# Storage order of the token-block sums in both feed-forward layers, with their producers and the seven-product matmuls that stream them

A Trainium2 kernel in raw Bass, reviewed for correctness before it was run.

## The reference

~~~python
import jax, jax.numpy as jnp
from jax import lax
import numpy as np
D_MODEL = 1024
BATCH = 1
SEQ = 512
DEPTH = 1
D_MIX = D_MODEL
GLA_WIDTH = D_MIX // 2
GLA_HEADS = 4
GLA_DV = GLA_WIDTH // GLA_HEADS
GLA_DK = GLA_DV // 2
GLA_KW = GLA_HEADS * GLA_DK
GLA_GATE_RANK = 16
GLA_TAU = 16.0
GLA_CHUNK = 64
ATT_WIDTH = D_MIX - GLA_WIDTH
ATT_HEADS = 8
ATT_HD = ATT_WIDTH // ATT_HEADS
ROT_DIM = ATT_HD // 4
ROPE_THETA = 500000.0
DILATED_PATTERNS = ((128, 1), (512, 4), (2048, 16))
ATT_BLOCK = 128
D_FF = 2816
EPS = 1e-6
IN_SIZES = (GLA_KW, GLA_KW, GLA_WIDTH, GLA_WIDTH, GLA_GATE_RANK, ATT_WIDTH, ATT_WIDTH, ATT_WIDTH)
D_IN = GLA_KW * 2 + GLA_WIDTH * 2 + GLA_GATE_RANK + ATT_WIDTH * 3
kernel_name = "hymba_gla_dilated_macaron_layer"
def rms_norm(x, g):
    xf = x.astype(jnp.float32)
    y = xf * lax.rsqrt(jnp.mean(xf * xf, axis=-1, keepdims=True) + EPS)
    return (y * g.astype(jnp.float32)).astype(x.dtype)
def swiglu(x, w1, w3, w2):
    return (jax.nn.silu(x @ w1) * (x @ w3)) @ w2
def rope_tables(positions):
    inv_freq = ROPE_THETA ** (-jnp.arange(0, ROT_DIM, 2, dtype=jnp.float32) / ROT_DIM)
    ang = positions.astype(jnp.float32)[..., None] * inv_freq
    return jnp.cos(ang)[:, :, None, :], jnp.sin(ang)[:, :, None, :]
def rope_partial(t, cos, sin):
    half = ROT_DIM // 2
    cos = cos.astype(t.dtype)
    sin = sin.astype(t.dtype)
    t1 = t[..., :half]
    t2 = t[..., half:ROT_DIM]
    return jnp.concatenate([t1 * cos - t2 * sin, t2 * cos + t1 * sin, t[..., ROT_DIM:]], axis=-1)
def gla_chunked(q, k, v, log_a):
    B, H, S, dk = q.shape
    dv = v.shape[-1]
    n = S // GLA_CHUNK
    def chunks(t):
        return t.astype(jnp.float32).reshape(B, H, n, GLA_CHUNK, t.shape[-1])
    q, k, v, g = chunks(q), chunks(k), chunks(v), chunks(log_a)
    b = jnp.cumsum(g, axis=3)
    b_last = b[:, :, :, -1:, :]
    q_dec = q * jnp.exp(b)
    k_inv = k * jnp.exp(-b)
    k_tail = k * jnp.exp(b_last - b)
    causal = jnp.tril(jnp.ones((GLA_CHUNK, GLA_CHUNK), dtype=bool))
    a = jnp.where(causal, jnp.einsum('bhnid,bhnjd->bhnij', q_dec, k_inv), 0.0)
    o_intra = jnp.einsum('bhnij,bhnje->bhnie', a, v)
    u = jnp.einsum('bhnjd,bhnje->bhnde', k_tail, v)
    decay = jnp.exp(b_last[:, :, :, 0, :])
    def step(state, inp):
        dec_c, u_c = inp
        return dec_c[..., None] * state + u_c, state
    init = jnp.zeros((B, H, dk, dv), jnp.float32)
    _, s_prev = lax.scan(step, init, (jnp.moveaxis(decay, 2, 0), jnp.moveaxis(u, 2, 0)))
    s_prev = jnp.moveaxis(s_prev, 0, 2)
    o_inter = jnp.einsum('bhnid,bhnde->bhnie', q_dec, s_prev)
    return (o_intra + o_inter).reshape(B, H, S, dv)
def dilated_branch(q, k, v, window, dilation):
    B, H, S, hd = q.shape
    L = S // dilation
    span = window // dilation
    nb = -(-L // ATT_BLOCK)
    Lp = nb * ATT_BLOCK
    def to_blocks(t):
        t = t.reshape(B, H, L, dilation, hd).transpose(0, 1, 3, 2, 4)
        t = jnp.pad(t, ((0, 0), (0, 0), (0, 0), (0, Lp - L), (0, 0)))
        return t.reshape(B, H, dilation, nb, ATT_BLOCK, hd)
    qb, kb, vb = to_blocks(q), to_blocks(k), to_blocks(v)
    shift = ((0, 0), (0, 0), (0, 0), (1, 0), (0, 0), (0, 0))
    kk = jnp.concatenate([jnp.pad(kb[:, :, :, :-1], shift), kb], axis=4)
    vv = jnp.concatenate([jnp.pad(vb[:, :, :, :-1], shift), vb], axis=4)
    s = jnp.einsum('bhrnqd,bhrnkd->bhrnqk', qb, kk).astype(jnp.float32)
    blk = jnp.arange(nb)[:, None, None]
    qi = jnp.arange(ATT_BLOCK)[None, :, None] + ATT_BLOCK
    ki = jnp.arange(2 * ATT_BLOCK)[None, None, :]
    dist = qi - ki
    mask = (dist >= 0) & (dist <= span) & (blk * ATT_BLOCK + ki - ATT_BLOCK >= 0)
    s = jnp.where(mask, s, -jnp.inf)
    m = jnp.max(s, axis=-1, keepdims=True)
    p = jnp.exp(s - m)
    den = jnp.sum(p, axis=-1, keepdims=True)
    o = jnp.einsum('bhrnqk,bhrnkd->bhrnqd', p.astype(v.dtype), vv).astype(jnp.float32) / den
    lse = (m + jnp.log(den))[..., 0]
    o = o.reshape(B, H, dilation, Lp, hd)[:, :, :, :L].transpose(0, 1, 3, 2, 4).reshape(B, H, S, hd)
    lse = lse.reshape(B, H, dilation, Lp)[:, :, :, :L].transpose(0, 1, 3, 2).reshape(B, H, S)
    return o, lse
def dilated_attention(q, k, v):
    outs, lses = [], []
    for window, dilation in DILATED_PATTERNS:
        o, lse = dilated_branch(q, k, v, window, dilation)
        outs.append(o)
        lses.append(lse)
    w = jax.nn.softmax(jnp.stack(lses, axis=0), axis=0)
    return jnp.sum(w[..., None] * jnp.stack(outs, axis=0), axis=0)
def setup_inputs(seed: int = 0) -> dict:
    key = jax.random.key(seed)
    ks = jax.random.split(key, 20)
    f32 = jnp.float32
    def nrm(k, shape, fan_in):
        return jax.random.normal(k, shape, f32) * (fan_in ** -0.5)
    def gain(k, shape):
        return 1.0 + 0.02 * jax.random.normal(k, shape, f32)
    x = jax.random.normal(ks[0], (BATCH, SEQ, D_MODEL), f32)
    positions = jnp.broadcast_to(jnp.arange(SEQ, dtype=jnp.int32)[None, :], (BATCH, SEQ))
    return {
        "x": x,
        "positions": positions,
        "ffn1_norm": gain(ks[1], (DEPTH, D_MODEL)),
        "ffn1_w1": nrm(ks[2], (DEPTH, D_MODEL, D_FF), D_MODEL),
        "ffn1_w3": nrm(ks[3], (DEPTH, D_MODEL, D_FF), D_MODEL),
        "ffn1_w2": nrm(ks[4], (DEPTH, D_FF, D_MODEL), D_FF),
        "mix_norm": gain(ks[5], (DEPTH, D_MODEL)),
        "w_in": nrm(ks[6], (DEPTH, D_MODEL, D_IN), D_MODEL),
        "gla_w_a2": nrm(ks[7], (DEPTH, GLA_GATE_RANK, GLA_KW), GLA_GATE_RANK),
        "gla_b_a": 0.01 * jax.random.normal(ks[8], (DEPTH, GLA_KW), f32),
        "gla_out_norm": gain(ks[9], (DEPTH, GLA_WIDTH)),
        "att_out_norm": gain(ks[10], (DEPTH, ATT_WIDTH)),
        "w_out": nrm(ks[11], (DEPTH, D_MIX, D_MODEL), D_MIX),
        "ffn2_norm": gain(ks[12], (DEPTH, D_MODEL)),
        "ffn2_w1": nrm(ks[13], (DEPTH, D_MODEL, D_FF), D_MODEL),
        "ffn2_w3": nrm(ks[14], (DEPTH, D_MODEL, D_FF), D_MODEL),
        "ffn2_w2": nrm(ks[15], (DEPTH, D_FF, D_MODEL), D_FF),
        "final_norm": gain(ks[16], (D_MODEL,)),
    }
def reference(x, positions, ffn1_norm, ffn1_w1, ffn1_w3, ffn1_w2, mix_norm, w_in, gla_w_a2, gla_b_a,
              gla_out_norm, att_out_norm, w_out, ffn2_norm, ffn2_w1, ffn2_w3, ffn2_w2, final_norm):
    B, S, _ = x.shape
    cos, sin = rope_tables(positions)
    offsets = []
    acc = 0
    for size in IN_SIZES[:-1]:
        acc += size
        offsets.append(acc)
    for l in range(DEPTH):
        x = x + 0.5 * swiglu(rms_norm(x, ffn1_norm[l]), ffn1_w1[l], ffn1_w3[l], ffn1_w2[l])
        h = rms_norm(x, mix_norm[l])
        proj = h @ w_in[l]
        gq, gk, gv, gr, ga, aq, ak, av = jnp.split(proj, offsets, axis=-1)
        def heads(t, nh):
            return t.reshape(B, S, nh, -1).transpose(0, 2, 1, 3)
        log_a = jax.nn.log_sigmoid((ga @ gla_w_a2[l] + gla_b_a[l]).astype(jnp.float32)) / GLA_TAU
        o_gla = gla_chunked(heads(gq, GLA_HEADS) * (GLA_DK ** -0.5), heads(gk, GLA_HEADS),
                            heads(gv, GLA_HEADS), heads(log_a, GLA_HEADS))
        o_gla = rms_norm(o_gla, gla_out_norm[l].reshape(GLA_HEADS, 1, GLA_DV))
        o_gla = o_gla.transpose(0, 2, 1, 3).reshape(B, S, GLA_WIDTH).astype(x.dtype) * jax.nn.silu(gr)
        q = rope_partial(aq.reshape(B, S, ATT_HEADS, ATT_HD), cos, sin) * (ATT_HD ** -0.5)
        k = rope_partial(ak.reshape(B, S, ATT_HEADS, ATT_HD), cos, sin)
        v = av.reshape(B, S, ATT_HEADS, ATT_HD)
        o_att = dilated_attention(q.transpose(0, 2, 1, 3), k.transpose(0, 2, 1, 3), v.transpose(0, 2, 1, 3))
        o_att = o_att.transpose(0, 2, 1, 3).reshape(B, S, ATT_WIDTH)
        o_att = rms_norm(o_att, att_out_norm[l]).astype(x.dtype)
        x = x + jnp.concatenate([o_gla, o_att], axis=-1) @ w_out[l]
        x = x + 0.5 * swiglu(rms_norm(x, ffn2_norm[l]), ffn2_w1[l], ffn2_w3[l], ffn2_w2[l])
    return rms_norm(x, final_norm)
_drawn_inputs = setup_inputs
def setup_inputs(seed=0):
    import zlib
    import numpy as np
    out = dict(_drawn_inputs(seed))
    spreads = {}
    factors = {'ffn1_norm': 4.655,
     'gla_b_a': 25.91,
     'gla_out_norm': 156.916,
     'att_out_norm': 87.273,
     'ffn2_norm': 25.359,
     'final_norm': 23.348}
    for name, (base, spread) in spreads.items():
        noise = np.random.default_rng([zlib.crc32(name.encode()), seed]).standard_normal(out[name].shape)
        drawn = base * np.exp(spread * noise) if base else spread * noise
        out[name] = __import__('jax').numpy.asarray(drawn.astype(out[name].dtype))
    for name, factor in factors.items():
        out[name] = (out[name] * factor).astype(out[name].dtype)
    return out
~~~

## The kernel before

This version passed the check below.

Parts that the change does not touch are left out, as marked.

~~~python
import math
from contextlib import ExitStack
import numpy as np
import concourse.bass as bass
from concourse import mybir
F32 = mybir.dt.float32
F32R = mybir.dt.float32r
I32 = mybir.dt.int32
U32 = mybir.dt.uint32
ALU = mybir.AluOpType
ACT = mybir.ActivationFunctionType
P = 128
D = 1024
S = 512
KC = D // P
ST = S // P
D_FF = 2816
FT = D_FF // P
PARTS = ((0, 12), (12, 22))
GLA_W, GLA_H, GLA_DV, GLA_DK, GLA_KW, GLA_RANK, CHUNK = 512, 4, 128, 64, 256, 16, 64
ATT_W, ATT_H, HD, ROT = 512, 8, 64, 16
NCH = S // CHUNK
EPS = 1e-6
THETA = 500000.0
PATTERNS = ((128, 1), (512, 4), (2048, 16))
GQ, GK, GV, GR, GA, AQ, AK, AV = 0, 256, 512, 1024, 1536, 1552, 2064, 2576
T_GQ, T_GK, T_GR, T_AQ, T_AK, T_GA = 0, 2, 4, 8, 9, 16
UP_W, A_W, V_W = 2 * D, 2 * D, 4 * S
FFN_UNITS = FT + 2 * KC
FFN_TILES = 2 * FT + 2 * KC
MIX_UNITS = 4 + 2 + 2 + 4 + 4
GA_COLS = 32
MIX_TILES = 1 + 16 + 8 + 8
BANK_CREDIT = 4
LAST_KC = PARTS[1][1] - PARTS[1][0]
LAST_UNITS, STAIR = LAST_KC // 2, 4
WARM = 9
FIRST_SQUARES = 3
SEVEN = {(0, 0): (5, 6, 7, 8, 9, 10, 11), (0, 12): tuple(range(10)), (2, 0): tuple(range(4, 12)),
         (2, 12): tuple(range(10))}
TOKEN_SUMS = {0: {1: (1,), 2: (2, 3)}, 2: {0: (1,), 1: (2, 3)}}
PAIRS = KC // 2
QUAD = 4 * P
B21_AT, B22_AT, B11_AT, B12_AT = 0, QUAD, 2 * QUAD, 3 * QUAD
UP_AT = {(0, 0): B11_AT, (0, 1): B12_AT, (1, 0): B21_AT, (1, 1): B22_AT}
G_FFN1, G_MIX, G_FFN2, G_FINAL, G_GLA, G_ATT, G_BA = 0, 8, 16, 24, 32, 36, 40
N_GAINS = 42
C_ID, C_ONE, C_FREQ, C_SGN, C_EPS = 0, 128, 256, 257, 258
N_CONST = 259
M_STRIP, M_TRI, M_SCAN = 0, 512, 1024
N_MASKS = 1536
ATT_TILES = ((0, 1), (2,), (3,))
PER_PAIR = len(ATT_TILES)
ATT_STEPS = PER_PAIR * ATT_H // 2
HALF = S // 2
PROB_BUFS = 3
MOVES = 16
MOVES_BEFORE = {2: range(0, 5), 3: range(5, 11), 4: range(11, MOVES)}
SHARED_FROM = 8
NORM = {0: 0, 2: 2}
OUT_BANKS = (0, 1, 4, 5, 2, 3, 6, 7)
LAST_BANKS = (4, 2, 3, 5, 0, 1, 6, 7)
OUT_GROUP = 4
TILE_STEPS = (0, 1, 2, 4, 5, 7)
HEAD_STEPS = (0, 0, 1, 1, 2, 3, 4, 4, 5, 6)
PART_STEPS = (7, 8, 10, 11, 12, 13, 13, 14)
MAGIC = 1.5 * 2.0 ** 23
TWO_PI = (6.28125, 0.00193500518798828125, 2 * math.pi - 6.28125 - 0.00193500518798828125)
SCORE_SCALE = HD ** -0.5
FAR = -1e30
def layer_program(nc, xw_dram, positions, gains_in, up1, down1, w_proj, w_ga, w_v, w_a2, w_o, up2, down2,
                  const_in, masks_in, final_gain, out):
    ctx = ExitStack()
    with ctx:
        def sb(name, shape, dt=F32, scope=ctx):
            return scope.enter_context(nc.sbuf_tensor(name, shape, dt))
        def sem(name):
            return ctx.enter_context(nc.semaphore(name))
# ... lines 79 to 116 left out
        snap_up = [masks[:, j * S:(j + 1) * S] for j in range(2)]
        gains = sb("gains", [P, N_GAINS, 1])
        credit = sb("credit", [P, 1])
        wa2 = sb("wa2", [P, GLA_KW])
        rstd = sb("rstd", [P, S])
        rstd_tok = sb("rstd_tok", [P, ST])
        nrm = sb("nrm", [P, 3, ST])
        sb("nrm_fill", [P, 8])
        sumsq = sb("sumsq", [P, S])
        square = sb("square", [P, S])
        rope_c = sb("rope_c", [P, S])
        rope_s = sb("rope_s", [P, S])
        ones_r = sb("ones_r", [P, P], F32R)
        ang, turn, part = rope_c, snap_up[0], snap_up[1]
        ident = const[:, C_ID:C_ID + P]
        ones = const[:, C_ONE:C_ONE + P]
        def ffn_memory(n):
            scope = ExitStack()
            gate = sb(f"gate{n}", [P, S], F32, scope)
            prod = sb(f"prod{n}", [P, S], F32, scope)
            above = ExitStack()
            sums = sb(f"tok_sums{n}", [P, PAIRS, 2, 4, S // 2], F32R, above)
            above.close()
            if n == 2:
                token = (sb("x_tok", [P, ST, D], F32, scope),
                         sb("tok_sq", [P, 2 * ST], F32, scope), sb("tok_ms", [P, ST], F32, scope),
                         sb("x_blocks", [P, ST, D], F32, scope))
            scope.close()
            tok_sums[n] = sums
            return (*hidden_mem[n], gate, prod), token if n == 2 else None
        tok_sums = {}
        ffn_mem = {1: ffn_memory(1)[0]}
        mix = ExitStack()
        gt.append([gt1_0, sb("gt1_1", [P, S], F32, mix)])
        gt.append([sb(f"gt2_{p}", [P, S], F32, mix) for p in range(2)])
        negm = sb("negm", [P, 4 * ATT_H], F32, mix)
        den = sb("den", [P, 4 * ATT_H], F32, mix)
        rden = sb("rden", [P, 4 * ATT_H], F32, mix)
        late = ExitStack()
        probs = [[sb(f"probs{j}_{e}", [P, S], F32, late) for e in range(2)] for j in range(PROB_BUFS)]
        probsT = [[sb(f"probsT{j}_{e}", [P, S], F32, late) for e in range(2)] for j in range(2)]
        o_hi = sb("o_hi", [P, 2, S], F32R, late)
        o_lo = sb("o_lo", [P, 2, S], F32R, late)
# ... lines 160 to 181 left out
        banks = ctx.enter_context(nc.psum_tensor("banks", [P, 8, S], F32))
# ... lines 183 to 322 left out
        U_LAST = 2 * FFN_UNITS + MIX_UNITS - KC
        N_UNITS = U_LAST + LAST_UNITS
        T_LAST = 2 * FFN_TILES + MIX_TILES - KC
# ... lines 326 to 336 left out
        def proj_col(w, k):
            return (w * KC + k) * P
        def by_half(tokens):
            return tokens.rearrange("p (a f) -> p a f", f=S // 2)
        def spare(lo, hi, step=1):
            return x[:, lo:hi:step, S:S + 2 * P]
        def sums_slot(s):
# ... lines 344 to 346 left out
        def sums_before(s):
            return [r for r in range(s) if sums_slot(r) == sums_slot(s)][-1:]
        def block_sum(s, lo, hi):
            return spare(lo, hi) if sums_slot(s) else block_sums[:, lo:hi, :]
        def last_bank(t, half):
# ... lines 352 to 409 left out
        def _(sp):
# ... lines 411 to 417 left out
            def load_blocks(u, src):
# ... lines 419 to 421 left out
                if sums_slot(s):
                    sp.wait_ge(sums_ready, PAIRS * (1 if u < U_MIX else 2))
                for row, at in ((0, B22_AT), (4, B11_AT)):
                    sp.dma_start(block_sum(s, row, row + 2), src[:, at:at + QUAD].rearrange("p (a f) -> p a f", f=2 * P)
# ... lines 426 to 526 left out
        def _(act):
            def split(u, i, size):
                act.wait_ge(w_in[u % 2], 16 * (u // 2 + 1) + 16 * i)
                nc.scalar.activation(w_hi[slot_of(u)][:, 0:size], raw[u % 2][:, 0:size], ACT.Copy).then_inc(w_round, 1)
            def round_raw(u, side):
                act.wait_ge(w_in[u % 2], 16 * (u // 2 + 1))
                hi = w_hi[(first_half[u] + side) % 2]
                if side == 0:
                    nc.scalar.activation(hi[:, 0:2 * QUAD], raw[u % 2][:, B11_AT:B11_AT + 2 * QUAD],
                                         ACT.Copy).then_inc(w_part_round, 1)
                else:
                    nc.scalar.activation(hi[:, 0:QUAD], raw[u % 2][:, B22_AT:B22_AT + QUAD], ACT.Copy)
            def round_sums(u, side):
# ... lines 540 to 543 left out
                nc.scalar.activation(hi[:, at:at + 2 * QUAD].rearrange("p (a f) -> p a f", f=2 * P),
                                     block_sum(s, 4 * side, 4 * side + 4), ACT.Copy).then_inc(w_round, 1)
            def round_half(m):
                u, side = halves[m]
# ... lines 548 to 552 left out
            def split_next(u, i, tiles):
                if isinstance(i, int):
                    u, i = u + 2 * i, 0
                    if split_count(u) + 1 < len(halves):
                        act.wait_ge(tile_done, tiles)
                        round_half(split_count(u) + 1)
                else:
                    act.wait_ge(tile_done, tiles)
                    split(u + 2, i, unit_size(u + 2))
            def round_h(layer, m, col):
# ... lines 563 to 571 left out
            def round_squares(n):
                if n:
                    act.wait_ge(sq_added, 9 * n)
                else:
                    act.wait_ge(first_sum, KC - 1)
                nc.scalar.activation(sum_halves[n][0], sumsq[:], ACT.Copy).then_inc(sq_round, 1)
            def move_blocks(n):
                a, b = n // 4, n % 4
                if n == 0:
                    act.wait_ge(x_turned, KC)
                act.dma_start(
                    x_tok[32 * b:32 * b + 32, :, :].rearrange("p t (c f) -> p (t c) f", f=P)[:, :, 32 * a:32 * a + 32],
                    x_blocks[32 * a:32 * a + 32, :, :].rearrange("p t (c f) -> p (t c) f", f=P)[:, :, 32 * b:32 * b + 32],
                ).then_inc(x_moved, 16)
            def scale_pair(layer, p):
                done, gain = PAIRS * (layer // 2) + p, G_FFN2 if layer else G_FFN1
                if p:
                    act.wait_ge(sums_step, 3 * done)
                elif layer == 0:
                    act.wait_ge(w_split, 1)
                for e in range(2):
                    k = 2 * p + e
                    ins = nc.scalar.activation(spare(2 * e, 2 * e + 2), by_half(x[:, k, 0:S]), ACT.Copy,
                                               scale=gains[:, gain + k, :])
                ins.then_inc(h_scaled, 1)
            def round_pair(layer, p):
                act.wait_ge(sums_step, 3 * (PAIRS * (layer // 2) + p) + 3)
                nc.scalar.activation(tok_sums[1 + layer // 2][:, p, 0, :, :], spare(4, 8), ACT.Copy).then_inc(sums_round, 1)
            def ffn(layer, base, tbase, g_hi, gate, prod, next_gain):
                gb = FT * (layer // 2)
                for kind, u0, t0, n, a in ffn_phases(base, tbase):
                    def silu(f):
                        if u0 + f in sevens:
                            act.wait_ge(gate_scaled, sevens.index(u0 + f) + 1)
                        else:
                            act.wait_ge(tile_out, BANK_CREDIT + t0 + 2 * f + 1)
                        nc.scalar.activation(gate[:], gate[:], ACT.Silu).then_inc(silu_done, 1)
                    def round_g(f):
                        if u0 + f in sevens:
                            act.wait_ge(g_made, sevens.index(u0 + f) + 1)
                        act.wait_ge(tile_out, BANK_CREDIT + t0 + 2 * f + 2)
                        nc.scalar.activation(g_hi[:, f, :], prod[:], ACT.Copy).then_inc(g_round, 1)
                    def snap(f, term):
                        s = sevens.index(u0 + f)
                        act.wait_ge(term_done, 3 * s + term + 1)
                        if term == 2 and layer == 0 and a:
                            act.wait_ge(ang_sin, 2)
                        if term == 2 and s >= 2:
                            act.wait_ge(up_whole, s - 1)
                        to = (gates_of(bank_set(a, f))[:, 0, :], gates_of(bank_set(a, f))[:, 1, :], snap_up[s % 2])[term]
                        nc.scalar.activation(to, left_up(bank_set(a, f)), ACT.Copy).then_inc(snap_taken, 1)
                    def copy_gate_minor(f):
                        act.wait_ge(tile_done, t0 + 2 * f + 1)
                        act.wait_ge(g_ready, gb + a + f)
                        nc.scalar.activation(by_half(gate[:]), gates_of(bank_set(a, f))[:, :, HALF:S], ACT.Copy).then_inc(gate_minor, 1)
                    def copy_up_minor(f):
                        act.wait_ge(tile_done, t0 + 2 * f + 2)
                        nc.scalar.activation(prod[:, 0:HALF], left_up(bank_set(a, f))[:, HALF:S], ACT.Copy).then_inc(up_minor, 1)
                    def up_phase():
                        made = TOKEN_SUMS[layer] if a == 0 else {}
# ... lines 632 to 714 left out
                    for j in range(2):
                        if j and layer == 0 and a:
                            nc.scalar.activation(wa2_hi[:], wa2[:], ACT.Copy).then_inc(wa2_round, 1)
                        down(n // 2 - 1, j)
            act.dma_start(gains[:].rearrange("p n a -> p (n a)"), gains_in).then_inc(gains_in_sem, 16)
            for m in range(KC):
                act.wait_ge(xw_in[m] if m < KC - 1 else w_in[0], 16)
                nc.scalar.activation(w_hi[0][:, first_cols(m)], x[:, m, S:S + 2 * P],
                                     ACT.Copy).then_inc(first_round if m < KC - 1 else w_round, 1)
                if m == 0:
                    act.wait_ge(gains_in_sem, 16)
# ... lines 726 to 734 left out
            act.wait_ge(const_landed, 32)
            nc.scalar.activation(ones_r[:], ones, ACT.Copy).then_inc(ones_rounded, 1)
            ffn(0, 0, 0, ffn_mem[1][0], ffn_mem[1][2], ffn_mem[1][3], G_MIX)
            act.wait_ge(ang_sin, 2)
            nc.scalar.activation(rope_s[:], rope_s[:], ACT.Sin).then_inc(rope_tab, 1)
            nc.scalar.activation(rope_c[:], rope_c[:], ACT.Sin).then_inc(rope_tab, 1)
            act.wait_ge(tile_done, T_MIX + 2)
            nc.scalar.activation(gate_in[:, 0, :], ps[4][:], ACT.Copy).then_inc(gate_round, 1)
            root(1)
            U, T = U_MIX - 1, T_MIX
# ... lines 745 to 782 left out
            def move_tile(n, w):
                t = T + 17 + 2 * n + w
                act.wait_ge(tile_done, t + 1)
                act.wait_ge(tile_out, BANK_CREDIT + t)
                nc.scalar.activation(projT[:, T_AQ + 2 * n + w, :], ps[w][:], ACT.Copy).then_inc(tile_out, 1)
            def square_gla(g):
                act.wait_ge(og_done, g + 1)
# ... lines 790 to 799 left out
            act.wait_ge(gla_rstd, 1)
            nc.scalar.activation(spread_halves[0], sq_gla[0], ACT.Copy).then_inc(spread_round, 1)
            def exp_scores(s):
                for e in range(2):
# ... lines 804 to 810 left out
            def round_quarter(u, q, tiles):
                cols = slice(q * S, q * S + S)
                if q == 0:
                    act.wait_ge(tile_done, tiles)
                    act.wait_ge(w_in[u % 2], 16 * (u // 2 + 1))
                nc.scalar.activation(w_hi[slot_of(u)][:, cols], raw[u % 2][:, cols],
                                     ACT.Copy).then_inc(quarter_round if q < 3 else w_round, 1)
            def scale_scalar(s):
                act.wait_ge(rden_done, s + 1)
# ... lines 820 to 826 left out
            def move_probsT(s):
                width = strip_width(s)
                for e in range(2):
                    q = 2 * s + e
                    act.wait_ge(pt_done, q + 1)
                    if s >= 2:
                        act.wait_ge(pv_done, s - 1)
                    nc.scalar.activation(probsT[s % 2][e][:, 0:width], ps[2 + e][:, 0:width], ACT.Copy).then_inc(pt_out, 1)
            def high_concat(g):
                act.wait_ge(gla_half, g + 1)
                nc.scalar.activation(cat_hi[:, g, :], o_gla[g][:], ACT.Copy).then_inc(cat_round, 1)
            def high_heads(p):
                act.wait_ge(pv_done, PER_PAIR * (p + 1))
# ... lines 840 to 842 left out
            def round_heads(p):
                act.wait_ge(att_scaled, p + 1)
                nc.scalar.activation(head_tiles(p)[0], head_raw(p), ACT.Copy).then_inc(att_round, 1)
            move_tile(0, 1)
            split_next(U + 9, 0, T + 19)
# ... lines 848 to 871 left out
            act.wait_ge(att_summed, 3)
            nc.scalar.activation(att_sum_halves[0], sq_att[0], ACT.Copy).then_inc(att_sq_round, 1)
            UO, TO = U + 13, T + 25
            act.wait_ge(gla_part_done, OUT_GROUP)
# ... lines 876 to 930 left out
        def _(dve):
# ... lines 932 to 945 left out
            def low_half(m):
# ... lines 947 to 951 left out
                if side == 0:
                    dve.wait_ge(w_part_round, s + 1)
                    nc.vector.tensor_tensor(lo[:, 0:2 * QUAD], raw[u % 2][:, B11_AT:B11_AT + 2 * QUAD],
                                            hi[:, 0:2 * QUAD].bitcast(F32), ALU.subtract).then_inc(w_part, 1)
                    dve.wait_ge(w_round, m + 1)
                else:
# ... lines 958 to 961 left out
                nc.vector.tensor_tensor(quads(lo[:, at:at + 2 * QUAD]), block_sum(s, 4 * side, 4 * side + 4),
                                        quads(hi[:, at:at + 2 * QUAD]).bitcast(F32), ALU.subtract).then_inc(w_split, 1)
            def split_half(m):
                u, side = halves[m]
# ... lines 966 to 1000 left out
            def reciprocal_root(root, n, out):
                dve.wait_ge(root_done, root)
                nc.vector.reciprocal(out, out).then_inc(rstd_done, 1)
                dve.wait_ge(rstd_done, n + 1)
            def sum_pair(layer, p):
                made = 3 * (PAIRS * (layer // 2) + p)
                dve.wait_ge(h_scaled, PAIRS * (layer // 2) + p + 1)
                if p:
                    dve.wait_ge(sums_ready, made // 3)
                b12 = spare(1, 2)
                nc.vector.tensor_tensor(spare(4, 7, 2), spare(0, 4, 3), b12.broadcast_to([P, 2, HALF]),
                                        ALU.subtract).then_inc(sums_step, 1)
                dve.wait_ge(sums_step, made + 1)
                nc.vector.scalar_tensor_tensor(spare(5, 6), spare(4, 5), -1.0, spare(3, 4),
                                               ALU.mult, ALU.subtract).then_inc(sums_step, 1)
                dve.wait_ge(sums_step, made + 2)
                nc.vector.scalar_tensor_tensor(spare(7, 8), spare(5, 6), -1.0, spare(2, 3),
                                               ALU.mult, ALU.subtract).then_inc(sums_step, 1)
            def low_pair(layer, p):
                sums = tok_sums[1 + layer // 2]
                dve.wait_ge(sums_round, PAIRS * (layer // 2) + p + 1)
                nc.vector.tensor_tensor(sums[:, p, 1, :, :], spare(4, 8), sums[:, p, 0, :, :].bitcast(F32),
                                        ALU.subtract).then_inc(sums_ready, 1)
            def ffn(layer, base, tbase, g_hi, g_lo, gate, prod, next_gain):
                gb = FT * (layer // 2)
                for kind, u0, t0, n, a in ffn_phases(base, tbase):
                    if in_tokens(layer, kind, a):
                        continue
                    def gate_of_eight(f):
                        t, bank = t0 + 2 * f, 4 if u0 + f == 0 else 2 * (f % 2)
                        dve.wait_ge(tile_done, t + 1)
                        nc.vector.tensor_tensor(gate[:], ps[bank][:], rstd[:], ALU.mult).then_inc(tile_out, 1)
                    def product_of_eight(f):
                        t, bank = t0 + 2 * f, 4 if u0 + f == 0 else 2 * (f % 2)
                        dve.wait_ge(tile_done, t + 2)
                        dve.wait_ge(silu_done, gb + a + f + 1)
                        nc.vector.tensor_tensor(prod[:], ps[bank + 1][:], gate[:], ALU.mult).then_inc(tile_out, 1)
                    def gate_of_seven(f):
                        s, t = sevens.index(u0 + f), t0 + 2 * f
                        right = slice(HALF, S)
                        dve.wait_ge(gate_minor, s + 1)
                        nc.vector.tensor_tensor(by_half(gate[:]), gates_of(bank_set(a, f))[:, :, 0:HALF], by_half(gate[:]),
                                                ALU.add).then_inc(tile_out, 1)
# ... lines 1044 to 1110 left out
                    def down(i, j):
                        m = 2 * i + j
                        dve.wait_ge(tile_done, t0 + m + 1)
                        dve.wait_ge(tile_out, BANK_CREDIT + t0 + m)
                        nc.vector.tensor_tensor(prod[:], ps[down_bank(a, j)][:], rstd[:], ALU.mult).then_inc(down_scaled, 1)
# ... lines 1116 to 1182 left out
            U, T = U_MIX - 1, T_MIX
            def query_tile(w, t):
                dve.wait_ge(tile_done, t + 1)
                nc.vector.tensor_tensor(projT[:, T_GQ + w, :], ps[w][:], rstd[:], ALU.mult).then_inc(tile_out, 1)
            query_tile(0, T)
# ... lines 1188 to 1190 left out
            def project(unit, tile, t):
                for w in range(2):
                    dve.wait_ge(tile_done, t + w + 1)
                    nc.vector.tensor_tensor(projT[:, tile + w, :], ps[2 * ((unit + 1) % 2) + w][:], rstd[:],
                                            ALU.mult).then_inc(tile_out, 1)
            def values_out(values, banks, t0):
                dve.wait_ge(tok_diag, 1)
                for t in range(ST):
                    dve.wait_ge(tile_done, t0 + t + 1)
                    nc.vector.tensor_scalar(values[:, t, :], ps[banks[t]][:], rstd_tok[:, t:t + 1], None,
                                            ALU.mult).then_inc(tile_out, 1)
# ... lines 1202 to 1330 left out
            def add_tokens(t, half):
                cols = slice(half * S, half * S + S)
                dve.wait_ge(tile_done, T_LAST + 2 * t + half + 1)
                dve.wait_ge(x_moved, 16 * MOVES)
                nc.vector.scalar_tensor_tensor(x_tok[:, t, cols], last_bank(t, half)[:], rstd_tok[:, t:t + 1], x_tok[:, t, cols],
# ... lines 1336 to 1342 left out
            def token_rstd(t):
# ... lines 1344 to 1353 left out
                nc.vector.scalar_tensor_tensor(y, z, -2.0, v, ALU.mult, ALU.mult).then_inc(tok_rstd, 1)
            def scale_tokens(t, lo, hi):
                cols = slice(lo, hi)
                dve.wait_ge(tok_rstd, t + 1)
                nc.vector.scalar_tensor_tensor(quarters(x_tok[:, t, cols]), quarters(x_tok[:, t, cols]),
                                               nrm[:, 1, t:t + 1], final_gains(lo, hi), ALU.mult, ALU.mult).then_inc(fin_done, 1)
            def token_norm(spare):
                for t in range(2):
                    add_tokens(t, 0)
# ... lines 1363 to 1422 left out
            for t in range(ST):
                dve.wait_ge(tile_done, T + 13 + t + 1)
                nc.vector.tensor_scalar(x[:, 2 * t:2 * t + 2, S:S + 2 * P],
                                        ps[(2, 3, 0, 1)[t]][:].rearrange("p (a f) -> p a f", a=2),
# ... lines 1427 to 1467 left out
            UO, TO = U + 13, T + 25
# ... lines 1469 to 1477 left out
            for m in range(KC):
                if m == KC - 1:
                    low_h(16 + 6, 6, G_FFN2)
                dve.wait_ge(tile_done, TO + m + 1)
                nc.vector.tensor_tensor(x[:, m, 0:S], x[:, m, 0:S], ps[OUT_BANKS[m]][:], ALU.add).then_inc(tile_out, 1)
                if m == OUT_GROUP - 1:
# ... lines 1484 to 1501 left out
        def _(pe):
# ... lines 1503 to 1506 left out
            def tile_of(slot, w, bank, order=range(KC), wait=None, base=0, hidden_g=None, col_of=proj_col):
                m_hi, m_lo = hidden_g or (h_hi, h_lo)
                for pos, k in enumerate(order):
# ... lines 1510 to 1512 left out
                    last = product(ps[bank][:], w_hi[slot][:, col:col + P], w_lo[slot][:, col:col + P],
                                   m_hi[:, k, :], m_lo[:, k, :], pos == 0, pos == len(order) - 1)
                last.then_inc(tile_done, 1)
            def channel_sums(n, bank):
                pe.wait_ge(ones_rounded, 1)
                pe.wait_ge(sq_split, n + 1)
                high, low = sum_halves[n]
                nc.tensor.matmul(ps[bank][:], ones_r[:], high, start=True, stop=False)
                nc.tensor.matmul(ps[bank][:], ones_r[:], low, start=False, stop=True).then_inc(sums_done, 1)
            def ffn(layer, base, tbase, g_hi, g_lo, gate, prod):
                gb, sums = FT * (layer // 2), tok_sums[1 + layer // 2]
                for kind, u0, t0, n, a in ffn_phases(base, tbase):
                    if in_tokens(layer, kind, a):
                        continue
                    def eight(f):
                        first = layer and a == 0 and f == 0
                        pe.wait_ge(w_split, split_count(u0 + f))
                        for w in range(2):
                            t = t0 + 2 * f + w
                            if not u0 + f == 2:
                                pe.wait_ge(tile_out, t + BANK_CREDIT - 3)
                            tile_of(slot_of(u0 + f), w, 2 * (f % 2) + w, wait=h_ready if first and w == 0 else None,
                                    base=8 * layer, col_of=up_col)
                            if first and w == 1:
                                pe.wait_ge(sq_added, 9 * layer)
                                pe.wait_ge(tile_out, BANK_CREDIT + t0)
                                channel_sums(NORM[layer], 6)
                    def seven(f):
                        s, t, m = sevens.index(u0 + f), t0 + 2 * f, first_half[u0 + f]
                        gates, up_left = gates_of(bank_set(a, f)), left_up(bank_set(a, f))
                        left, right = slice(0, HALF), slice(HALF, S)
                        def wide_term(out, side, at, tokens, start=False):
                            hi, lo = w_hi[(m + side) % 2], w_lo[(m + side) % 2]
                            for p in range(PAIRS):
                                cols, both = slice(at + p * P, at + p * P + P), tokens(p)
                                nc.tensor.matmul(by_half(out), hi[:, cols], both, start=start and p == 0, stop=False,
                                                 skip_group_check=True)
                                last = nc.tensor.matmul(out[:, left], lo[:, cols], both[:, 0, :], start=False,
                                                        stop=p == PAIRS - 1, skip_group_check=True)
                            return last
                        def narrow_term(out, side, at, tokens):
                            hi, lo = w_hi[(m + side) % 2], w_lo[(m + side) % 2]
                            for p in range(PAIRS):
                                cols, both = slice(at + p * P, at + p * P + P), tokens(p)
                                nc.tensor.matmul(out, hi[:, cols], both[:, 0, :], start=p == 0, stop=False,
                                                 skip_group_check=True)
                                nc.tensor.matmul(out, hi[:, cols], both[:, 1, :], start=False, stop=False,
                                                 skip_group_check=True)
                                nc.tensor.matmul(out, lo[:, cols], both[:, 0, :], start=False, stop=p == PAIRS - 1,
                                                 skip_group_check=True)
                        def block(odd, half):
                            return lambda p: h_both[:, :, 2 * p + odd, half]
                        def summed(j):
                            return lambda p: sums[:, p, :, j, :]
                        pe.wait_ge(w_part, s + 1)
                        pe.wait_ge(tile_out, t + BANK_CREDIT - 2)
                        pe.wait_ge(sums_ready, PAIRS * (layer // 2 + 1))
                        wide_term(up_left, 0, 0, block(0, left), start=True).then_inc(term_done, 1)
                        pe.wait_ge(w_split, m + 1)
                        narrow_term(shared_term(bank_set(a, f)), 0, 2 * QUAD, summed(0))
                        pe.wait_ge(snap_taken, 3 * s + 1)
                        wide_term(up_left, 0, 3 * QUAD, summed(1)).then_inc(term_done, 1)
                        wide_term(gates[:, 0, :], 0, QUAD, block(1, left)).then_inc(seven_half, 1)
                        pe.wait_ge(w_split, m + 2)
                        pe.wait_ge(snap_taken, 3 * s + 2)
                        wide_term(up_left, 1, QUAD, summed(2)).then_inc(term_done, 1)
                        wide_term(gates[:, 1, :], 1, 2 * QUAD, block(1, right)).then_inc(tile_done, 1)
                        pe.wait_ge(snap_taken, 3 * s + 3)
                        wide_term(up_left, 1, 0, summed(3)).then_inc(tile_done, 1)
                    def first_unit():
                        def weights_ready(k, own, whole):
                            if k < KC - 1:
                                pe.wait_ge(own, k + 1)
                            else:
                                pe.wait_ge(whole, 1)
                        for k in range(KC):
                            weights_ready(k, first_round, w_round)
                            pe.wait_ge(h_round, k + 1)
                            for w in range(2):
                                col = (2 * k + w) * P
                                nc.tensor.matmul(ps[4 + w][:], w_hi[0][:, col:col + P], h_hi[:, k, :],
                                                 start=k == 0, stop=False)
                            weights_ready(k, first_split, w_split)
                            pe.wait_ge(h_ready, k + 1)
                            for w in range(2):
                                col = (2 * k + w) * P
                                nc.tensor.matmul(ps[4 + w][:], w_hi[0][:, col:col + P], h_lo[:, k, :],
                                                 start=False, stop=False)
                                last = nc.tensor.matmul(ps[4 + w][:], w_lo[0][:, col:col + P], h_hi[:, k, :],
                                                        start=False, stop=k == KC - 1)
                                if k == KC - 1:
                                    last.then_inc(tile_done, 1)
                    def late_low(slot, w, bank, rounded, split):
                        rounded()
# ... lines 1607 to 1613 left out
                        for k in range(KC):
                            col = up_col(w, k)
                            last = nc.tensor.matmul(ps[bank][:], w_lo[slot][:, col:col + P], h_hi[:, k, :],
                                                    start=False, stop=k == KC - 1)
                        last.then_inc(tile_done, 1)
                    def second_unit():
                        late_low(1, 0, 2, lambda: pe.wait_ge(w_round, 2), lambda: pe.wait_ge(w_split, 2))
                        for k in range(KC):
                            col = up_col(1, k)
                            last = product(ps[3][:], w_hi[1][:, col:col + P], w_lo[1][:, col:col + P],
                                           h_hi[:, k, :], h_lo[:, k, :], k == 0, k == KC - 1)
                            if k == KC // 2 - 1:
                                channel_sums(0, 6)
                        last.then_inc(tile_done, 1)
                    def down(i, j, first=False):
                        t = t0 + 2 * i + j
                        pe.wait_ge(w_split, first_half[u0 + j] + 1 + 2 * i)
# ... lines 1631 to 1654 left out
            for k in range(KC):
                g = k % 4
                last = nc.tensor.matmul(ps[4][GA_COLS * g:GA_COLS * (g + 1), :], w_gate[:, k, :], x[:, k, 0:S],
                                        start=k < 4, stop=k >= 4)
            last.then_inc(tile_done, 1)
            pe.wait_ge(sq_added, 9)
            channel_sums(1, 6)
            U, T = U_MIX - 1, T_MIX
# ... lines 1663 to 1668 left out
            def project_values(unit, half, banks, free):
                slot = slot_of(U + unit)
                pe.wait_ge(w_split, split_count(U + unit))
                for t in range(ST):
# ... lines 1673 to 1680 left out
                    if half:
                        last.then_inc(tile_done, 1)
                if half == 0:
                    last.then_inc(v_half, 1)
# ... lines 1685 to 1732 left out
            def project_heads(n, w, half, chunks=None):
# ... lines 1734 to 1742 left out
                if KC - 1 in chunks:
                    last.then_inc(tile_done, 1)
            pe.wait_ge(tile_out, BANK_CREDIT + T + 1)
            for p in range(2):
# ... lines 1747 to 1749 left out
                product(ps[5 - p][:], wa2_hi[:, cols], wa2_lo[:, cols], gate_in[:, 0, :], gate_in[:, 1, :],
                        True, True).then_inc(z_done, 1)
            project(2, T + 3, T - 1)
            project(3, T + 5, T + 2)
            project(4, T + 7, T + 4)
            project_values(5, 0, (4, 5, 6, 7), lambda t: pe.wait_ge(*((z_out, 2 - t) if t < 2 else (sums_out, 2))))
            pe.wait_ge(tile_out, BANK_CREDIT + T + 9)
            pe.wait_ge(gla_ready, 3)
# ... lines 1758 to 1760 left out
            gla_scores(1, (0, 1))
            project_values(7, 0, (2, 3, 0, 1), lambda t: pe.wait_ge(ag_out, t + 1))
            gla_adds()
            project_values(8, 1, (2, 3, 0, 1), None)
# ... lines 1765 to 1848 left out
            UO, TO = U + 13, T + 25
# ... lines 1850 to 1946 left out
def _constants():
# ... lines 1948 to 1956 left out
    masks[:, M_TRI:M_TRI + S] = np.tile(tri, (1, ST))
# ... lines 1958 to 1967 left out
def kernel(x, positions, ffn1_norm, ffn1_w1, ffn1_w3, ffn1_w2, mix_norm, w_in, gla_w_a2, gla_b_a, gla_out_norm,
# ... lines 1969 to 1994 left out
    arrays = {
# ... lines 1996 to 2005 left out
        "w_a2": np.tile(np.pad(np.asarray(gla_w_a2)[0], ((0, GA_COLS - GLA_RANK), (0, 0))), (P // GA_COLS, 1)),
# ... lines 2007 to 2013 left out
    ap = {k: nc.dram_tensor("in_" + k, v.shape, mybir.dt.from_np(v.dtype), kind="ExternalInput").ap() for k, v in arrays.items()}
    out = nc.dram_tensor("out", (ST, P, D), F32, kind="ExternalOutput").ap()
# ... lines 2016 to 2021 left out
~~~

## The change

The seven-product units stream the high and low parts of three of the four block sums as one 512-column moving operand. The change stores the two parts of a sum next to each other, as `[P, PAIRS, 4, 2, S // 2]`, so that this operand is one contiguous run. The ScalarE rounding and the VectorE remainder write to the new positions. The three wide terms that use sums issue a flat matmul instead of a two-block one.

~~~diff
--- before.py
+++ after.py
@@ -134,9 +134,9 @@
             scope = ExitStack()
             gate = sb(f"gate{n}", [P, S], F32, scope)
             prod = sb(f"prod{n}", [P, S], F32, scope)
             above = ExitStack()
-            sums = sb(f"tok_sums{n}", [P, PAIRS, 2, 4, S // 2], F32R, above)
+            sums = sb(f"tok_sums{n}", [P, PAIRS, 4, 2, S // 2], F32R, above)
             above.close()
             if n == 2:
                 token = (sb("x_tok", [P, ST, D], F32, scope),
                          sb("tok_sq", [P, 2 * ST], F32, scope), sb("tok_ms", [P, ST], F32, scope),
@@ -595,9 +595,9 @@
                                                scale=gains[:, gain + k, :])
                 ins.then_inc(h_scaled, 1)
             def round_pair(layer, p):
                 act.wait_ge(sums_step, 3 * (PAIRS * (layer // 2) + p) + 3)
-                nc.scalar.activation(tok_sums[1 + layer // 2][:, p, 0, :, :], spare(4, 8), ACT.Copy).then_inc(sums_round, 1)
+                nc.scalar.activation(tok_sums[1 + layer // 2][:, p, :, 0, :], spare(4, 8), ACT.Copy).then_inc(sums_round, 1)
             def ffn(layer, base, tbase, g_hi, gate, prod, next_gain):
                 gb = FT * (layer // 2)
                 for kind, u0, t0, n, a in ffn_phases(base, tbase):
                     def silu(f):
@@ -1018,9 +1018,9 @@
                                                ALU.mult, ALU.subtract).then_inc(sums_step, 1)
             def low_pair(layer, p):
                 sums = tok_sums[1 + layer // 2]
                 dve.wait_ge(sums_round, PAIRS * (layer // 2) + p + 1)
-                nc.vector.tensor_tensor(sums[:, p, 1, :, :], spare(4, 8), sums[:, p, 0, :, :].bitcast(F32),
+                nc.vector.tensor_tensor(sums[:, p, :, 1, :], spare(4, 8), sums[:, p, :, 0, :].bitcast(F32),
                                         ALU.subtract).then_inc(sums_ready, 1)
             def ffn(layer, base, tbase, g_hi, g_lo, gate, prod, next_gain):
                 gb = FT * (layer // 2)
                 for kind, u0, t0, n, a in ffn_phases(base, tbase):
@@ -1540,14 +1540,18 @@
                     def seven(f):
                         s, t, m = sevens.index(u0 + f), t0 + 2 * f, first_half[u0 + f]
                         gates, up_left = gates_of(bank_set(a, f)), left_up(bank_set(a, f))
                         left, right = slice(0, HALF), slice(HALF, S)
-                        def wide_term(out, side, at, tokens, start=False):
+                        def wide_term(out, side, at, tokens, start=False, joined=False):
                             hi, lo = w_hi[(m + side) % 2], w_lo[(m + side) % 2]
                             for p in range(PAIRS):
                                 cols, both = slice(at + p * P, at + p * P + P), tokens(p)
-                                nc.tensor.matmul(by_half(out), hi[:, cols], both, start=start and p == 0, stop=False,
-                                                 skip_group_check=True)
+                                if joined:
+                                    nc.tensor.matmul(out, hi[:, cols], both.rearrange("p a f -> p (a f)"),
+                                                     start=start and p == 0, stop=False, skip_group_check=True)
+                                else:
+                                    nc.tensor.matmul(by_half(out), hi[:, cols], both, start=start and p == 0,
+                                                     stop=False, skip_group_check=True)
                                 last = nc.tensor.matmul(out[:, left], lo[:, cols], both[:, 0, :], start=False,
                                                         stop=p == PAIRS - 1, skip_group_check=True)
                             return last
                         def narrow_term(out, side, at, tokens):
@@ -1562,24 +1566,24 @@
                                                  skip_group_check=True)
                         def block(odd, half):
                             return lambda p: h_both[:, :, 2 * p + odd, half]
                         def summed(j):
-                            return lambda p: sums[:, p, :, j, :]
+                            return lambda p: sums[:, p, j, :, :]
                         pe.wait_ge(w_part, s + 1)
                         pe.wait_ge(tile_out, t + BANK_CREDIT - 2)
                         pe.wait_ge(sums_ready, PAIRS * (layer // 2 + 1))
                         wide_term(up_left, 0, 0, block(0, left), start=True).then_inc(term_done, 1)
                         pe.wait_ge(w_split, m + 1)
                         narrow_term(shared_term(bank_set(a, f)), 0, 2 * QUAD, summed(0))
                         pe.wait_ge(snap_taken, 3 * s + 1)
-                        wide_term(up_left, 0, 3 * QUAD, summed(1)).then_inc(term_done, 1)
+                        wide_term(up_left, 0, 3 * QUAD, summed(1), joined=True).then_inc(term_done, 1)
                         wide_term(gates[:, 0, :], 0, QUAD, block(1, left)).then_inc(seven_half, 1)
                         pe.wait_ge(w_split, m + 2)
                         pe.wait_ge(snap_taken, 3 * s + 2)
-                        wide_term(up_left, 1, QUAD, summed(2)).then_inc(term_done, 1)
+                        wide_term(up_left, 1, QUAD, summed(2), joined=True).then_inc(term_done, 1)
                         wide_term(gates[:, 1, :], 1, 2 * QUAD, block(1, right)).then_inc(tile_done, 1)
                         pe.wait_ge(snap_taken, 3 * s + 3)
-                        wide_term(up_left, 1, 0, summed(3)).then_inc(tile_done, 1)
+                        wide_term(up_left, 1, 0, summed(3), joined=True).then_inc(tile_done, 1)
                     def first_unit():
                         def weights_ready(k, own, whole):
                             if k < KC - 1:
                                 pe.wait_ge(own, k + 1)
~~~

## The check

The check is the build for the chip, then a run in the instruction-level simulator with its race detector on. The run must end, and the outputs must be finite and agree with the reference within bounds. The ways it can end:

A. it passes
B. a data race: two accesses to the same memory (SBUF, PSUM or DRAM) that nothing orders, a PSUM bank conflict among them
C. a semaphore race: a wait that different increments can meet, or an increment or clear that is not ordered with a wait and can change what the wait sees
D. deadlock or hang: instructions wait on each other for ever, whether the build finds the cycle, the simulator stops, or the run times out
E. NaN or inf turns up in an output or on the way
F. wrong values: finite, but they differ from the reference by more than the check allows
G. a read of memory that was never written or still holds another tile's data, or an access out of bounds
H. the build refuses the kernel: no space, an operand or instruction that the hardware rules do not allow, or a check of the builder such as low-precision accumulation
I. the chip stops the program with an error

## The review, before the run

**Index consistency across producers and consumers.** This matters most, because a missed index would silently swap a sum with its remainder.
- `round_pair` writes `[:, p, :, 0, :]`, which is [P, 4, 256], from `spare(4, 8)`, also [P, 4, 256].
- `low_pair` writes `[:, p, :, 1, :]` and subtracts `sums[:, p, :, 0, :].bitcast(F32)`, with the same shape.
- `summed(j)` now returns `sums[:, p, j, :, :]`, which is [P, 2, 256] with high at 0 and low at 1. The old `sums[:, p, :, j, :]` gave the same shape and order.
- `narrow_term` takes `both[:, 0, :]` and `both[:, 1, :]`, so it still gets high then low of sum 0.
- No other line shown indexes `tok_sums`.

**The flat matmul.** Within a pair the strides are 512 for j, 256 for the part and 1 for the column. Therefore `both.rearrange("p a f -> p (a f)")` merges into one run of 512. `up_left` is two-dimensional with 512 columns, since `left_up(...)[:, HALF:S]` is sliced that way elsewhere. Column c of the old `by_half(out)` and of the new `out` is the same PSUM word. Both forms write 512 fp32 words, one bank. `h_hi[:, k, :]` already streams 512 F32R columns, so the size is legal.

**Which calls are joined.** Only the `summed(1)`, `summed(2)` and `summed(3)` calls pass `joined=True`. The `block(...)` calls keep the two-block form, which they need because `h_both[:, :, 2 * p + odd, half]` is not contiguous.

**PSUM flags.** `start` and `stop` are unchanged. The first term starts the bank through `block(0, left)`. The joined terms pass `start=False` and accumulate on the same 512 columns as before. `skip_group_check=True` is on both branches, and the term order and arithmetic are the same.

**Semaphores.** No increment or wait moved. For one pair, `sums_step` reaches 3·done+3, then ScalarE rounds and increments `sums_round`. VectorE waits for that and increments `sums_ready`. PE waits `sums_ready` ≥ 4 for the first layer and ≥ 8 for the second, so both writes precede every read. High and low now interleave in 1 KiB pieces, but slabs of different p stay disjoint at 8 KiB each. Within one p the two writers are ordered.

**Memory shared with other tensors.** The total stays 32 KiB per partition, so allocation does not move. Inside an 8 KiB slab, ScalarE formerly wrote the first 4 KiB. It now writes alternate 1 KiB pieces through the slab and so reaches bytes that VectorE used to reach first.

In the second layer these bytes previously held mix tensors such as `probs` or `o_hi`. ScalarE's write follows `act.wait_ge(sums_step, ...)`, which follows VectorE's `sum_pair`. Both work on x after the output projection, and VectorE's adds there wait `tile_done`, so old readers are behind it. The later `x_tok` and `x_blocks` reuse follows the last seven-product unit, which reads all four pairs in either layout. This is the place of least trust, because the placement and ordering lines are partly left out.

**Build rules.** The ScalarE and VectorE operands have two free dimensions with an inner run of 256, all 4-byte. F32R to F32 keeps the element size, so the bitcast of a strided view needs no reshaping. The VectorE inputs both start at partition 0.

**Uninitialised reads and numerics.** Four sums × two parts × four pairs are all written before the first unit that reads them. Rounding and remainder are computed from the same values as before.

Chances: A 94%, B 2%, C 0.3%, D 0.3%, E 0.4%, F 1%, G 0.5%, H 1.3%, I 0.2%.

Forecast: A

## The result

The version passed the check. It also gave the right result on a Trainium2 chip.

## Which parts matter

Each of these was run through the same check:

- the change without its part at lines 599 to 599 (from `nc.scalar.activation(tok_sums[1 + layer // 2][:, p, 0, :, :], spare(4,`) of the kernel before: was refused by the build ("AssertionError: activation free size mismatch: AP[0] has 512 elements per partition, AP[1] has 1024 elements per partition /   line 737, in _: ffn(0, 0, 0, ffn_mem[1][0], ffn_mem[1][2], ffn_mem[1][3], G_MIX) /   line 710, in ffn: up_phase()")
- the change without its part at lines 1548 to 1549 (from `nc.tensor.matmul(by_half(out), hi[:, cols], both, start=start and p ==`) of the kernel before: passed the check
- the change without its part at lines 1574 to 1581 (from `wide_term(up_left, 0, 3 * QUAD, summed(1)).then_inc(term_done, 1)`) of the kernel before: passed the check

## Why

**Storage and index agreement.** The tensor is now `sb(f"tok_sums{n}", [P, PAIRS, 4, 2, S // 2], F32R, above)`. A partition still holds 4 · 4 · 2 · 256 · 4 bytes = 32 KiB, so the space that the tensor takes is unchanged.

The writers and the reader moved together. `round_pair` writes `[:, p, :, 0, :]`, which is 4 × 256 = 1024 elements, from `spare(4, 8)`, also 1024. `low_pair` writes `sums[:, p, :, 1, :]` and subtracts `sums[:, p, :, 0, :].bitcast(F32)`, again 1024 each. `summed(j)` returns `sums[:, p, j, :, :]`, which is 2 × 256 with the high part first, as before.

The run with the old ScalarE line shows what a half-done change does. In the new shape `[:, p, 0, :, :]` takes 2 × 256 = 512 elements, and the build refused it: "AP[0] has 512 elements per partition, AP[1] has 1024 elements per partition". The two axes have different lengths, so that slip is caught by its size.

By the same count the old `low_pair` operand would have 512 elements against 1024. The old `summed(j)` would ask for index 2 or 3 on an axis of length 2. Neither was run. A slip that would keep the shape is exchanging the 0 and the 1 on the part axis; the count would not show it, and it was not run either.

**The flat matmul.** In one pair the part axis steps 256 elements and the column axis 1, so `both.rearrange("p a f -> p (a f)")` is one run of 512. On the output, `by_half(out)` sends (a, f) to column 256·a + f, the same column as the flat `out`. Flags, term order and operands are equal in the two branches.

The runs agree. Removing the new branch in `wide_term`, or removing the three `joined=True` arguments, leaves two-block matmuls on the new layout, and both versions passed. The flat form is therefore an option in this check. Passing `joined=True` to a `block(...)` call would be the wrong slip: `h_both[:, :, 2 * p + odd, half]` takes 256 columns out of a longer row in each part, so the two parts are not one run. Not run.

**Order on the sums.** ScalarE waits `sums_step` ≥ 3·(4·(layer // 2) + p) + 3, which is reached after the three VectorE steps of that pair. It increments `sums_round`, VectorE waits for that and increments `sums_ready`. PE waits `pe.wait_ge(sums_ready, PAIRS * (layer // 2 + 1))`, which is 4 for layer 0 and 8 for layer 2. All four pairs are thus complete before a seven-product unit reads any. No wait or increment changed.

**Order on PSUM.** Before each joined term PE waits `snap_taken` for 3·s + 1, + 2 or + 3. ScalarE's `snap` reading of `left_up` waits `term_done` in turn, and `copy_up_minor` waits `tile_done`. The flat output touches the same 512 words of that bank, so the same waits cover it.

**Memory used again.** Within a pair's 8 KiB, ScalarE now writes alternate 1 KiB pieces instead of the first 4 KiB, so its first write reaches bytes that VectorE's remainder used to reach first. The run had the race detector on and passed. Which mix or token tensors lie on those bytes depends partly on lines left out, so the exact fence for each is not pinned here.

The evidence does not show whether the contiguous operand is faster.

## On a chip

This version gave the right result on a Trainium2 chip, but nothing shown says how many runs that covers or how its time compares with the earlier version. As the Trainium skill's PSUM page says, ScalarE writes leave the accumulate bits alone, so the `gates` terms that add onto copied snapshots depend on bits left by earlier matmuls; the code of those terms is the same before and after this change.

## The review in hindsight

The forecast of A was right. The deciding steps were the check that both writers and `summed(j)` index the new axes alike, and the column count showing that `by_half(out)` and the flat `out` name the same words. The two passing runs without the joined form bear out the second.

One statement was too strong: "a missed index would silently swap a sum with its remainder." The axes have lengths 4 and 2, so keeping the old ScalarE slice gives 512 elements against the 1024 of `spare(4, 8)`, and the build refused exactly that. Counting the elements of the old slice in the new shape would have shown it. An exchange of 0 and 1 on the part axis, by contrast, would keep the shape.

The place of least trust, reuse of the memory under `tok_sums`, was a fair choice because some ordering lines are left out. The passing run with the race detector closes it only as a result.

## What to carry to other kernels

When two axes of a buffer are exchanged, list every writer and reader and count the elements of each old slice in the new shape. With unequal axis lengths a forgotten line can be refused at build time, as the ScalarE one was here; look hardest at slips that keep the shape. When a blocked operand is replaced by a flat one, check that the input's strides merge into one run and that each output column stays the same word.
